# A change to a kernel

A Trainium2 kernel in raw Bass. Each change is traced through the code before it is run; then its result is given, and at the end why.

## The inputs

From the reference program:

~~~python
D_MODEL = 1024
BATCH = 1
SEQ = 1024
DEPTH = 1
D_MIX = D_MODEL
D_REC = D_MIX // 2
N_REC_BLOCKS = 8
REC_BLOCK = D_REC // N_REC_BLOCKS
CONV_WIDTH = 4
RGLRU_C = 8.0
D_ATT = D_MIX - D_REC
HEAD_DIM = 64
N_HEADS = D_ATT // HEAD_DIM
Q_BLOCK = 128
D_IN_PROJ = 2 * D_REC + 3 * D_ATT + N_HEADS
N_EXPERTS = 32
TOP_K = 4
D_EXPERT = D_MODEL
SWIGLU_LIMIT = 7.0
SWIGLU_ALPHA = 1.702
EXPERT_BLOCK = 128
EPS = 1e-6
kernel_name = "hybrid_rglru_fox_moe_layer"
_drawn_inputs = setup_inputs
def setup_inputs(seed: int = 0) -> dict:
    key = jax.random.key(seed)
    ks = jax.random.split(key, 24)
    f32 = jnp.float32
    L = DEPTH
    def nrm(k, shape, scale):
        return jax.random.normal(k, shape, f32) * scale
    a0 = jax.random.uniform(ks[9], (L, D_REC), f32, 0.9, 0.999)
    sig = a0 ** (1.0 / RGLRU_C)
    rg_lambda = jnp.log(sig) - jnp.log1p(-sig)
    return {
        "x": nrm(ks[0], (BATCH, SEQ, D_MODEL), 1.0),
        "ln1_w": 1.0 + nrm(ks[1], (L, D_MODEL), 0.02),
        "w_in": nrm(ks[2], (L, D_MODEL, D_IN_PROJ), D_MODEL ** -0.5),
        "conv_w": nrm(ks[3], (L, CONV_WIDTH, D_REC), CONV_WIDTH ** -0.5),
        "conv_b": nrm(ks[4], (L, D_REC), 0.02),
        "w_rg_a": nrm(ks[5], (L, N_REC_BLOCKS, REC_BLOCK, REC_BLOCK), REC_BLOCK ** -0.5),
        "b_rg_a": nrm(ks[6], (L, D_REC), 0.02),
        "w_rg_i": nrm(ks[7], (L, N_REC_BLOCKS, REC_BLOCK, REC_BLOCK), REC_BLOCK ** -0.5),
        "b_rg_i": nrm(ks[8], (L, D_REC), 0.02),
        "rg_lambda": rg_lambda,
        "b_forget": jax.random.uniform(ks[10], (L, N_HEADS), f32, 1.0, 4.0),
        "q_norm_w": 1.0 + nrm(ks[11], (L, HEAD_DIM), 0.02),
        "k_norm_w": 1.0 + nrm(ks[12], (L, HEAD_DIM), 0.02),
        "rec_out_norm_w": 1.0 + nrm(ks[13], (L, D_REC), 0.02),
        "attn_out_norm_w": 1.0 + nrm(ks[14], (L, D_ATT), 0.02),
        "w_out": nrm(ks[15], (L, D_MIX, D_MODEL), D_MIX ** -0.5),
        "ln2_w": 1.0 + nrm(ks[16], (L, D_MODEL), 0.02),
        "w_router": nrm(ks[17], (L, D_MODEL, N_EXPERTS), D_MODEL ** -0.5),
        "b_router": nrm(ks[18], (L, N_EXPERTS), 0.01),
        "w_gate_up": nrm(ks[19], (L, N_EXPERTS, D_MODEL, 2 * D_EXPERT), D_MODEL ** -0.5),
        "b_gate_up": nrm(ks[20], (L, N_EXPERTS, 2 * D_EXPERT), 0.02),
        "w_down": nrm(ks[21], (L, N_EXPERTS, D_EXPERT, D_MODEL), D_EXPERT ** -0.5),
        "b_down": nrm(ks[22], (L, N_EXPERTS, D_MODEL), 0.02),
    }
def setup_inputs(seed=0):
    import zlib
    import numpy as np
    out = dict(_drawn_inputs(seed))
    spreads = {}
    factors = {'b_rg_a': 4.714,
     'b_rg_i': 4.983,
     'q_norm_w': 2.759,
     'k_norm_w': 2.759,
     'b_gate_up': 6.825,
     'b_down': 7.832}
    for name, (base, spread) in spreads.items():
        noise = np.random.default_rng([zlib.crc32(name.encode()), seed]).standard_normal(out[name].shape)
        drawn = base * np.exp(spread * noise) if base else spread * noise
        out[name] = __import__('jax').numpy.asarray(drawn.astype(out[name].dtype))
    for name, factor in factors.items():
        out[name] = (out[name] * factor).astype(out[name].dtype)
    return out
~~~

## The kernel

This version passes the check below. Parts that the changes do not touch are left out, as marked.

~~~python
from contextlib import ExitStack
import concourse.bass as bass
from concourse import mybir
P = 128
D = 1024
S = 1024
T = S // P
KT = D // P
DR = 512
CT = DR // P
H, HD = 8, 64
TAPS = 4
E_, TOPK = 32, 4
CHUNK = 256
# ... lines 15 to 20 stand in the diff
EPS = 1e-6
LIMIT, ALPHA = 7.0, 1.702
F32, F32R, BF16, F16, I32, U32 = (mybir.dt.float32, mybir.dt.float32r, mybir.dt.bfloat16, mybir.dt.float16,
                                  mybir.dt.int32, mybir.dt.uint32)
ACT = mybir.ActivationFunctionType
ALU = mybir.AluOpType
AX = mybir.AxisListType
KIB = 1024
# ... lines 29 to 32 left out
        self.eng, self.sem, self.n = eng, sem, 0
# ... lines 34 to 37 left out
def stage_a(nc, m, a):
    with ExitStack() as ctx:
        def at(name, shape, dt, off):
            return nc.alloc_sbuf_tensor_at("A_" + name, shape, dt, offset=m.base + off)
        def sem(name):
            m.done_sems.append(nc.alloc_semaphore(name="A_" + name))
            return m.done_sems[-1]
        def psum(name, shape):
            return ctx.enter_context(nc.psum_tensor("A_" + name, shape, F32))
# ... lines 47 to 51 left out
        w_hi = [at(f"w_hi{i}", [P, KT, P], F32R, o + 4 * KIB * (3 + i)) for i in range(2)]
        w_lo = [at(f"w_lo{i}", [P, KT, P], F32R, o + 4 * KIB * (5 + i)) for i in range(2)]
# ... lines 54 to 102 left out
        w_in_s = [sem(f"w_in{i}") for i in range(3)]
# ... lines 104 to 113 left out
        tables, hi_s, mid_s, rest_s, rs_mm = (sem(n) for n in ("tables", "hi_s", "mid_s", "rest_s", "rs_mm"))
# ... lines 115 to 144 left out
        def _(pool):
# ... lines 146 to 171 left out
            for c in range(CT):
                for half in range(2):
                    lo, hi = half * HD, (half + 1) * HD
                    pool.dma_start(wa[lo:hi, c, :], a.w_rg_a[0, 2 * c + half]).then_inc(wblk_in, 16)
                    pool.dma_start(wi[lo:hi, c, :], a.w_rg_i[0, 2 * c + half]).then_inc(wblk_in, 16)
# ... lines 177 to 191 left out
        def _(act):
            step = Chain(act, act_step)
            def split_hi(n):
                act.wait_ge(w_in_s[n % 3], 16 * (n // 3 + 1))
                if n < 16:
                    if n >= 2:
                        act.wait_ge(proj_s, n - 1)
                    act.activation(w_hi[n % 2][:], w_st[n % 3][:], ACT.Copy).then_inc(whi_s, 1)
                else:
                    if n == 16:
                        act.wait_ge(rec_s, CT)
                    act.activation(v_hi[:, :, (n - 16) * P:(n - 15) * P], w_st[n % 3][:], ACT.Copy).then_inc(whi_s, 1)
            def squares(t):
# ... lines 205 to 207 left out
                act.activation(rscale[:], x_rows[:, t, :], ACT.Square, accum_out=ss[:, t:t + 1]).then_inc(squared, 1)
# ... lines 209 to 211 left out
            def h_part(g):
                half, k = g // KT, g % KT
                act.wait_ge(turned, g + 1)
                act.activation(h_hi[:, k, half * 512:(half + 1) * 512], p_g[g % 2][:, g // 2 % 2, :], ACT.Copy,
                               scale=ln1[:, k:k + 1]).then_inc(h_hi_s, 1)
# ... lines 217 to 233 left out
            def recur(c):
# ... lines 235 to 237 left out
                act.activation(rgate[:], p_g[0][:].rearrange("p a b -> p (a b)"), ACT.Sigmoid,
                               bias=b_a[:, c:c + 1]).then_inc(sig_s, 1)
                for b in range(2):
                    r, o_ = slice(b * HD, (b + 1) * HD), (b + 1) % 2 * HD
                    ins = act.activation(igate[r, :], p_g[1][o_:o_ + HD].rearrange("p a b -> p (a b)"), ACT.Sigmoid,
                                         bias=b_i[r, c:c + 1])
# ... lines 244 to 247 left out
                act.activation(rgate[:], rgate[:], ACT.Tanh, scale=decay_pos[:, c:c + 1]).then_inc(tanh_s, 1)
# ... lines 249 to 251 left out
            for n in range(16):
# ... lines 253 to 256 left out
                if n < 8 and n % 2 == 0:
# ... lines 258 to 260 left out
                    act.activation(u_pad[:, TAPS - 1:TAPS - 1 + S], pin, ACT.Copy).then_inc(u_s, 1)
                    if n == 0:
# ... lines 263 to 267 left out
                        act.activation(zexp[:, 0:CT], zabs[:, 0:CT], ACT.Exp, scale=-1.0).then_inc(lam_exp, 1)
# ... lines 269 to 276 left out
                else:
# ... lines 278 to 280 left out
                    act.activation(m.qk[:, j, :], pin, ACT.Copy).then_inc(qk_s, 1)
# ... lines 282 to 292 left out
                    if j == 1:
                        act.wait_ge(lam_abs, 2)
                        act.activation(zexp, zabs, ACT.Exp, scale=-1.0).then_inc(lam_exp, 1)
# ... lines 296 to 322 left out
        def _(dve):
            step = Chain(dve, dve_step)
            def split_lo(n):
                dve.wait_ge(whi_s, n + 1)
                hi = w_hi[n % 2][:] if n < 16 else v_hi[:, :, (n - 16) * P:(n - 15) * P]
                lo = w_lo[n % 2][:] if n < 16 else v_lo[:, :, (n - 16) * P:(n - 15) * P]
                dve.tensor_tensor(lo, w_st[n % 3][:], f32(hi), ALU.subtract).then_inc(wlo_s, 1)
# ... lines 330 to 475 left out
        def _(pe):
# ... lines 477 to 534 left out
            def gates(c):
# ... lines 536 to 541 left out
                for half in range(2):
                    for g, w in enumerate((wa, wi)):
                        for b in range(2):
                            r, o_ = slice(b * HD, (b + 1) * HD), (b + g) % 2 * HD
# ... lines 546 to 590 left out
            for t in range(T):
                if t >= 4:
                    pe.wait_ge(v_act, t - 3)
                for k in range(KT):
                    r = slice(t * P, (t + 1) * P)
                    o_ = p_in[(t // 2) % 2][:, t % 2, :]
# ... lines 597 to 603 left out
def stage_b(nc, m, a):
    with ExitStack() as ctx:
        def at(name, shape, dt, off):
            return nc.alloc_sbuf_tensor_at("B_" + name, shape, dt, offset=m.base + off)
        def sem(name):
            return ctx.enter_context(nc.semaphore("B_" + name))
        c_key = at("c_key", [P, H, S], F32, 0)
        wide = [at(f"wide{i}", [P, S], F32, (48 + 4 * i) * KIB) for i in range(3)]
# ... lines 612 to 620 left out
        p_t = ctx.enter_context(nc.psum_tensor("B_p_t", [P, S], F32))
        p_o = [ctx.enter_context(nc.psum_tensor(f"B_p_o{i}", [P, DR], F32)) for i in range(2)]
# ... lines 623 to 631 left out
        blocks = [(T - 1 - q, q) for q in range(T // 2)]
# ... lines 633 to 668 left out
        def _(pe):
# ... lines 670 to 679 left out
            def score_pair(n):
# ... lines 681 to 693 left out
                for e in range(2):
                    pe.matmul(p_s[e][:, L - P:L], m.ident_b[:], m.mask_b[:], start=False, stop=True,
                              skip_group_check=True).then_inc(score_mm, 1)
# ... lines 697 to 718 left out
            def weigh(u, side):
# ... lines 720 to 726 left out
                for b in range(i + 1):
                    for e in range(2):
                        ins = pe.matmul(p_o[0][e * HD:(e + 1) * HD, o:o + P], m.v[:, b, (h + e) * HD:(h + e + 1) * HD],
                                        turned_of(n + e)[:, b * P:(b + 1) * P], start=b == 0, stop=b == i,
                                        skip_group_check=True)
# ... lines 732 to 769 left out
        def _(act):
# ... lines 771 to 775 left out
            def exps(n):
                L = P * (where(n)[0] + 1)
                act.wait_ge(neg_s, n + 1)
                act.activation(tile_of(n)[:, 0:L], tile_of(n)[:, 0:L], ACT.Exp, bias=neg_top[:, n:n + 1],
                               accum_out=m.row_sum[:, n:n + 1]).then_inc(exp_s, 1)
# ... lines 781 to 827 left out
        def _(dve):
# ... lines 829 to 834 left out
            def subtract(n):
# ... lines 836 to 845 left out
                dve.tensor_tensor_reduce(out=tile_of(n)[:, 0:L], in0=p_s[n % 2][:, 0:L], in1=c_key[:, h, 0:L],
                                         scale=1.0, scalar=-3.0e38, op0=ALU.subtract, op1=ALU.max,
                                         accum_out=top[:, n:n + 1]).then_inc(score_s, 1)
# ... lines 849 to 910 left out
def stage_c(nc, m, a):
    with ExitStack() as ctx:
        def at(name, shape, dt, off):
            return nc.alloc_sbuf_tensor_at("C_" + name, shape, dt, offset=m.base + off)
        def sem(name):
            return ctx.enter_context(nc.semaphore("C_" + name))
# ... lines 917 to 931 left out
        p_o = [ctx.enter_context(nc.psum_tensor(f"C_p_o{i}", [P, D], F32)) for i in range(2)]
# ... lines 933 to 989 left out
        def _(act):
# ... lines 991 to 1004 left out
            for t in range(T):
# ... lines 1006 to 1019 left out
                act.activation(h2t[t % 2][:, 4:8, :].rearrange("p k n -> p (k n)"), p_m[1][:], ACT.Copy).then_inc(h2t_s, 1)
        @block.vector
        def _(dve):
            step = Chain(dve, dve_step)
            for c in range(CT):
                dve.wait_ge(mix_hi_s, c + 1)
                dve.tensor_tensor(mix_lo[:, c, :], m.rec[:, c, :], f32(mix_hi[:, c, :]), ALU.subtract).then_inc(mix_lo_s, 1)
            for half in range(2):
# ... lines 1028 to 1032 left out
                if half == 0:
                    for i in range(2):
                        k = KT - 2 + i
                        dve.wait_ge(wo_hi_s, i + 1)
                        dve.tensor_tensor(m.wo_lo[:, k, :], wo_raw[:, k, :], f32(m.wo_hi[:, k, :]),
                                          ALU.subtract).then_inc(wo_lo_s, 1)
                for c in range(CT):
                    dve.wait_ge(mix_hi_s, CT + 4 * half + c + 1)
                    dve.tensor_tensor(mix_lo[:, CT + c, r], m.att[:, c, r], f32(mix_hi[:, CT + c, r]),
                                      ALU.subtract).then_inc(mix_lo_s, 1)
# ... lines 1043 to 1074 left out
        def _(pe):
            def part(t, ks):
                r = slice(t * P, (t + 1) * P)
                for half in range(2):
                    w = slice(half * 512, (half + 1) * 512)
                    for k in ks:
                        if t == 0 and k < CT:
                            pe.wait_ge(mix_lo_s, k + 1)
                        o_ = p_o[t % 2][:, w]
# ... lines 1084 to 1140 left out
def stage_d(nc, m, a):
# ... lines 1142 to 1144 left out
    TK = T * TOPK
    NG = TK // GROUP
    UP = 2.0 ** 15
    with ExitStack() as ctx:
        place = [16 * NSLOT * KIB]
        gaps = [(112 * KIB, 124 * KIB), (144 * KIB, 152 * KIB)]
        def at(name, shape, dt):
            n = 2 if dt == F16 else 4
            for s_ in shape[1:]:
                n *= s_
            off = place[0]
            for lo, hi in gaps:
                if off < hi and off + n > lo:
                    off = hi
            place[0] = off + -(-n // 64) * 64
            assert place[0] <= 186 * KIB - 8 * KIB or off >= 181 * KIB or place[0] <= 180 * KIB
            return nc.alloc_sbuf_tensor_at("D_" + name, shape, dt, offset=m.base + off)
        def sem(name):
            return ctx.enter_context(nc.semaphore("D_" + name))
# ... lines 1164 to 1168 left out
        kind, share, upto, start = (at(n, [P, NV, E_], F32) for n in ("kind", "share", "upto", "start"))
# ... lines 1170 to 1199 left out
        def _(sp):
# ... lines 1201 to 1204 left out
            for q in range(NSLOT):
                sp.dma_start(m.w_st[q][:], weights_of(a, e, q)).then_inc(m.w_in[q], 16)
# ... lines 1207 to 1219 left out
        def _(act):
# ... lines 1221 to 1223 left out
            act.activation(m.bias[:], p_b[:, 0:24, :].rearrange("p j e -> p e j"), ACT.Copy).then_inc(bias_s, 1)
        @block.vector
        def _(dve):
            step = Chain(dve, dve_step)
            dve.tensor_tensor(ex[:], m.top8[:, :, 0:TOPK], m.top8[:, :, 0:1].to_broadcast([P, T, TOPK]),
                              ALU.subtract).then_inc(gap_s, 1)
# ... lines 1230 to 1293 left out
            step(dve.tensor_tensor(ex_lo[:], ex_q, ex_hi[:], ALU.subtract))
            for g in range(NG):
                dve.tensor_tensor(val_gate[:, g, 0], one_hi[:, g], spread(ex_hi[:], SLOTB), ALU.mult)
                dve.tensor_tensor(val_gate[:, g, 1], one_hi[:, g], spread(ex_lo[:], SLOTB), ALU.mult).then_inc(gate_s, 1)
# ... lines 1298 to 1303 stand in the diff
                                          op0=ALU.mult, op1=ALU.add))
        @block.tensor
        def _(pe):
            for t in range(T):
# ... lines 1308 to 1333 left out
NSLOT = 6
# ... lines 1335 to 1338 left out
    else:
        src = a.w_down[0][bass.ds(e, 1), :, (q - 4) * n:(q - 3) * n]
    return src.rearrange("o (k p) n -> p (o k) n", p=P)
# ... lines 1342 to 1347 stand in the diff
    NC = 12
    NG = 8
    CW = 256
    RI = 4
    NP = 4
    FREE = 2
    def slot(c):
        return (c // 4) * 2 + c % 2 if c < NG else 4 + (c - NG) // 2
    def part(c):
        return (c // 2) % 2 if c < NG else c % 2
    with ExitStack() as ctx:
        def at(name, shape, dt, off):
            return nc.alloc_sbuf_tensor_at(tag + "_" + name, shape, dt, offset=m.base + off)
        def sem(name):
            return ctx.enter_context(nc.semaphore(tag + "_" + name))
        w_st = m.w_st if fast else [at(f"w_st{i}", [P, KT, 2 * CW], F32, 16 * KIB * i) for i in range(NSLOT)]
        o = 16 * NSLOT
        if fast:
            w_hi = [at(f"w_hi{i}", [P, KT, CW], F16, (o + 4 * i) * KIB) for i in range(RI)]
            w_lo = [at(f"w_lo{i}", [P, KT, CW], F16, (o + 4 * (RI + i)) * KIB) for i in range(RI)]
        o += 8 * RI
        if fast:
            x_hi, x_lo = (at(n, [P, KT, CHUNK], F16, (o + 4 * i) * KIB) for i, n in enumerate(("x_hi", "x_lo")))
        else:
# ... lines 1372 to 1377 stand in the diff
        gate, sig, up = ([at(f"{n}{i}", [P, 2, CHUNK], F32, (168 + 4 * q + 2 * i) * KIB) for i in range(2)]
                         for q, n in enumerate(("gate", "sig", "up")))
        bias = at("bias", [P, 24], F32, 180 * KIB)
# ... lines 1381 to 1387 stand in the diff
        ln2 = at("ln2", [P, KT], F32, 180 * KIB + 576)
        ln2_peak = at("ln2_peak", [P, 1], F32, 180 * KIB + 640)
        p_g, p_u, p_d, p_t = ([ctx.enter_context(nc.psum_tensor(f"{tag}_{n}{i}", [P, 2, 256], F32)) for i in range(2)]
                              for n in ("p_g", "p_u", "p_d", "p_t"))
        w_in = m.w_in if fast else [sem(f"w_in{i}") for i in range(NSLOT)]
        hi_s, lo_s, gu_mm, d_mm = sem("hi_s"), sem("lo_s"), sem("gu_mm"), sem("d_mm")
        gate_s, up_s, yt_s, y_rows_s = sem("gate_s"), sem("up_s"), sem("yt_s"), sem("y_rows_s")
        sig_s, prod_s, a_s = sem("sig_s"), sem("prod_s"), sem("a_s")
        x_mm, x_hi_s, x_lo_s, y_mm = sem("x_mm"), sem("x_hi_s"), sem("x_lo_s"), sem("y_mm")
        gathered, scattered = m.gathered if fast else sem("gathered"), sem("scattered")
        bias_s, gates_s, idx_s = sem("bias_s"), sem("gates_s"), sem("idx_s")
        restored = sem("restored")
        cleared, gone_s, warm_s = sem("cleared"), sem("gone_s"), sem("warm_s")
# ... lines 1401 to 1412 stand in the diff
                    body(i, CHUNK)
                return
            lo = 0
            for v, w in enumerate(WIDTHS):
                hi = eng.value_load(m.bounds[0:1, v:v + 1], min_val=0, max_val=ITEMS - 1)
                with eng.If(hi > lo):
                    with eng.Fori(lo, hi) as i:
                        body(i, w)
                    eng.nop()
                lo = hi
        def expert(eng, i):
            return eng.value_load(m.items[0:1, bass.ds(i, 1)], min_val=0, max_val=E_ - 1)
# ... lines 1425 to 1434 left out
        def _(sp):
            def load(e, q):
                sp.dma_start(w_st[q][:], weights_of(a, e, q)).then_inc(w_in[q], 16)
            if fast:
                sp.dma_start(ln2[:], a.ln2_w[0].rearrange("(p k) -> p k", k=KT)).then_inc(ln2_in, 16)
            n_items = count(sp)
            def run():
                if fast:
                    e1 = expert(sp, 1)
                    sp.wait_ge(lo_s, 3)
                    load(e1, 0)
                    sp.wait_ge(lo_s, 4)
                    load(e1, 1)
                else:
# ... lines 1449 to 1474 stand in the diff
                sp.sem_inc(gone_s, 1)
            if_any(sp, n_items, run)
        @block.gpsimd
        def _(pool):
            def gather(i, k):
                pool.tensor_copy(idx_in[:], m.rows_in[:, bass.ds(i * NB, NB)]).then_inc(idx_s, 1)
                pool.wait_ge(idx_s, k)
                pool.sem_inc(gone_s, 1)
# ... lines 1483 to 1486 left out
            def send(i):
                pool.wait_ge(y_rows_s, FREE + NP * i + 2)
                pool.sem_inc(gone_s, 1)
# ... lines 1490 to 1493 left out
            n_items = count(pool)
            def run():
# ... lines 1496 to 1498 left out
                if fast:
                    pool.sem_inc(cleared, 1)
                    pool.sem_inc(idx_s, 1)
                    pool.sem_inc(gone_s, 1)
# ... lines 1503 to 1512 left out
                pool.memset(y_t[:], 0.0).then_inc(yt_s, FREE)
                pool.wait_ge(yt_s, FREE)
                pool.memset(y_rows[:], 0.0).then_inc(y_rows_s, FREE)
                pool.wait_ge(y_rows_s, FREE)
                pool.sem_inc(gate_s, FREE)
                pool.sem_inc(up_s, FREE)
                pool.wait_ge(x_mm, NP)
                pool.wait_ge(gathered, 16 * NB)
                gather(1, 2)
                def body(i, w):
                    send(i)
                    pool.tensor_copy(gates[:], m.gates[:, bass.ds(i * NB, NB)]).then_inc(gates_s, 1)
                    pool.wait_ge(x_mm, NP * (i + 2))
# ... lines 1526 to 1530 left out
                by_class(pool, n_items, body)
                send(n_items)
                pool.wait_ge(gathered, 16 * NB * (n_items + 2))
                pool.wait_ge(scattered, 16 * NB * (n_items + 1))
                pool.sem_inc(gone_s, 1)
            if_any(pool, n_items, run)
# ... lines 1537 to 1543 stand in the diff
                n = min(w - b * P, P)
                act.activation((x_hi if fast else x_f)[:, k0:k0 + 4, b * P:b * P + n],
                               p_t[g % 2][:].rearrange("p a (b n) -> p (a b) n", n=P)[:, :, 0:n], ACT.Copy, scale=SX
                               ).then_inc(x_hi_s, x_step(w))
            def y_part(i, j, nb):
                act.wait_ge(y_mm, NP * i + (j + 2) % NP + 1)
# ... lines 1550 to 1552 left out
                for b in range(nb):
                    ins = act.activation(y_rows[:, b, j * CW:(j + 1) * CW], p_t[j % 2][:, b, :], ACT.Copy,
                                         scale=gates[:, b:b + 1])
                ins.then_inc(y_rows_s, 1)
            n_items = count(act)
            def run():
                for g in range(NP):
                    x_part(0, g, CHUNK)
                    if fast and g == 1:
                        act.wait_ge(w_in[slot(0)], 16)
                        split_hi(0)
                if fast:
                    for c in range(1, RI):
                        act.wait_ge(w_in[slot(c)], 16)
                        split_hi(c)
                def body(i, w):
                    def sigmoid(j):
                        act.wait_ge(gate_s, FREE + NP * i + j + 1)
                        act.activation(sig[j % 2][:, :, 0:w], gate[j % 2][:, :, 0:w], ACT.Sigmoid, scale=ALPHA / S1
                                       ).then_inc(sig_s, 1)
                    def y_bias(j):
# ... lines 1574 to 1593 stand in the diff
                        x_part(i + 1, g, w)
                    for j in range(NP):
# ... lines 1596 to 1601 stand in the diff
            if_any(act, n_items, run)
        @block.vector
# ... lines 1604 to 1622 stand in the diff
                dve.wait_ge(x_hi_s, NP * i + x_step(w) * (g + 1))
                b = g // 2
                n = min(w - b * P, P)
                for h in range(2):
                    q = 4 * (g % 2) + 2 * h
                    r = (slice(None), slice(q, q + 2), slice(b * P, b * P + n))
                    ins = dve.scalar_tensor_tensor(out=x_lo[r], in0=p_t[g % 2][:, h, :].rearrange("p (b n) -> p b n", n=P)[:, :, 0:n],
                                                   scalar=SX, in1=x_hi[r], op0=ALU.mult, op1=ALU.subtract)
                ins.then_inc(x_lo_s, x_step(w))
            n_items = count(dve)
            def run():
# ... lines 1634 to 1639 stand in the diff
                        split_lo(c + 1, c, True)
                def body(i, w):
                    e = expert(dve, i)
                    dve.wait_ge(yt_s, FREE + NP * i)
                    of_expert = m.bias[:, bass.ds(e, 1), :].rearrange("p o j -> p (o j)")
                    dve.tensor_scalar(bias[:, 0:8], of_expert[:, 0:8], S1, None, ALU.mult)
                    dve.tensor_scalar(bias[:, 8:16], of_expert[:, 8:16], 1.0, S1, ALU.add, ALU.mult)
                    dve.tensor_copy(bias[:, 16:24], of_expert[:, 16:24]).then_inc(bias_s, 1)
                    def clip_gate(j):
                        if j == 0:
                            dve.wait_ge(bias_s, i + 1)
                        dve.wait_ge(gu_mm, NG * i + 2 * j + 1)
# ... lines 1652 to 1655 left out
                    def gate_times_sig(j):
                        dve.wait_ge(sig_s, NP * i + j + 1)
                        dve.tensor_tensor(gate[j % 2][:, :, 0:w], gate[j % 2][:, :, 0:w], sig[j % 2][:, :, 0:w],
                                          ALU.mult).then_inc(prod_s, 1)
                    def clip_up(j):
                        dve.wait_ge(gu_mm, NG * i + 2 * j + 2)
                        for h in range(2):
                            ins = dve.tensor_scalar(up[j % 2][:, h, 0:w], p_u[j % 2][:, h, 0:w],
                                                    bias[:, 8 + 2 * j + h:9 + 2 * j + h], S1 * (LIMIT + 1.0),
                                                    ALU.add, ALU.min)
                        ins.then_inc(up_s, 1)
                    def product(j):
                        dve.wait_ge(prod_s, NP * i + j + 1)
# ... lines 1669 to 1677 stand in the diff
                            clip_gate(j)
# ... lines 1679 to 1694 stand in the diff
                        ins.then_inc(judge_s, 1)
                        dve.wait_ge(judge_s, k)
                    dve.wait_ge(fold_s, 2 * (n_items + 1))
                    dve.wait_ge(ln2_in, 16)
                    judge(dve.tensor_scalar(total_all[:], total_all[:], 0.0, 0.0, ALU.mult, ALU.is_equal), 1)
                    judge(dve.tensor_reduce(out_of[:, 1:2], peak_min[:], AX.X, ALU.min), 2)
                    judge(dve.tensor_reduce(ln2_peak[:], ln2[:], AX.X, ALU.max, apply_absolute_value=True), 3)
# ... lines 1702 to 1708 stand in the diff
                    judge(dve.tensor_scalar(ln2_peak[0:1, :], p_g[0][0:1, 0, 0:1], 0.5, None, ALU.is_gt), 9)
                    judge(dve.tensor_tensor(m.n_redo[:], ln2_peak[0:1, :], m.n_items[:], ALU.mult), 10)
            if_any(dve, n_items, run)
        @block.tensor
        def _(pe):
            def turn_rows(i, g, w, free):
                if g == 0:
                    pe.wait_ge(gathered, 16 * NB * (i + 1))
                free()
                for q in range(4):
                    k = 4 * (g % 2) + q
                    ins = pe.transpose(p_t[g % 2][:, q // 2, (q % 2) * P:(q % 2 + 1) * P],
                                       rows[:, g // 2, k * P:(k + 1) * P], m.ident[:])
                ins.then_inc(x_mm, x_step(w))
            def turn_y(i, j, w):
                nb = blocks(w)
                if j < 2:
                    pe.wait_ge(yt_s, FREE + NP * i + j + 1)
                    pe.wait_ge(x_out_s, NP * (i + 1) + x_step(w) * (2 * nb - 1 + j))
                else:
                    pe.wait_ge(yt_s, FREE + NP * i + j - 3)
                    pe.wait_ge(y_rows_s, FREE + NP * i + j - 3)
                for b in range(nb):
                    for h in range(2):
                        ins = pe.transpose(p_t[j % 2][:, b, h * P:(h + 1) * P],
                                           y_t[:, 2 * j + h, b * P:(b + 1) * P], m.ident[:])
                ins.then_inc(y_mm, 1)
            n_items = count(pe)
            def run():
                for g in range(NP):
                    turn_rows(0, g, CHUNK, lambda: pe.wait_ge(x_out_s, g - 1) if g >= 2 else None)
                if fast:
                    for _ in range(12):
# ... lines 1742 to 1759 stand in the diff
                                ins = pe.matmul(banks[:, h, 0:w], staged(c)[:, k, h * P:(h + 1) * P], x[:, k, 0:w],
                                                start=h == 0 and k == 0, stop=k == KT - 1, skip_group_check=True)
                        if k1 == KT:
                            ins.then_inc(gu_mm if c < NG else d_mm, 1)
                    pe.wait_ge(x_out_s, NP * (i + 1))
                    for c in range(NG):
                        j = c // 2
                        pe.wait_ge(gate_s if c % 2 == 0 else up_s, NP * i + j + 1)
# ... lines 1768 to 1774 stand in the diff
                        if c < 2:
# ... lines 1776 to 1804 stand in the diff
                if fast:
                    pe.wait_ge(bad_s, 1)
                    pe.matmul(p_g[0][0:1, 0, 0:1], ln2_peak[:], ln2_peak[:], start=True, stop=True).then_inc(bad_mm, 1)
            if_any(pe, n_items, run)
class Memory:
    pass
def build(nc, a, stages="ABCDEF"):
# ... lines 1812 to 1814 left out
    def at(name, shape, dt, off):
        return nc.alloc_sbuf_tensor_at(name, shape, dt, offset=m.base + off)
# ... lines 1817 to 1834 left out
    NI = ITEMS + 1
    o = 188 * KIB
    m.bias = at("bias", [P, E_, 24], F32, o)
    m.rows_in = at("rows_in", [P, NB * NI], U32, o + 3 * KIB)
    m.rows_out = at("rows_out", [P, NB * NI], U32, o + 3 * KIB + 512)
    m.gates = at("gates", [P, NB * NI], F32, o + 4 * KIB)
    m.items = at("items", [1, NI + 1], I32, o + 4 * KIB + 512)
# ... lines 1842 to 1847 stand in the diff
        for s_ in shape[1:]:
            n *= s_
        off = place[0]
        place[0] += -(-n // 64) * 64
# ... lines 1852 to 1880 left out
    with ExitStack() as ctx:
        m.w_st = [at(f"E_w_st{q}", [P, KT, 512], F32, 16 * KIB * q) for q in range(NSLOT)]
        m.w_in = [ctx.enter_context(nc.semaphore(f"E_w_in{q}")) for q in range(NSLOT)]
# ... lines 1884 to 1907 left out
~~~

## The check

Each version is built for the chip and then run in the instruction-level simulator with its race detector on. The run must end, and the outputs must be finite and agree with the reference within bounds. A version can fail by a data race, a semaphore race, a deadlock, NaN or inf, wrong values, a read of memory that it has not written, or a refusal by the build. The simulator fills memory that was never written with NaN and refuses most reads of bytes that still belong to an earlier tile. The race detector takes semaphore waits and drains, with what follows from them, as order. Queue order serves between TensorE's matmuls and transposes, except in the row-tile case below; on another engine it does not order a compute instruction's write after an earlier compute instruction's read, whatever the distance. It also counts as data races, when nothing orders them, two engines on one PSUM bank and 32-partition quadrant, reads included; two matmuls from different row tiles of one tiling mode into one bank and quadrant; and two Pool instructions in which different Q7 cores both read or both write the same 16 partitions, the cores being counted from each operand's start partition. A wait on an engine's compute instruction covers its earlier compute instructions. Most reads of SBUF or PSUM bytes last written under another tensor's name are refused, padding included.

## Change 1, to the kernel above

~~~diff
--- before.py
+++ after.py
@@ -15,6 +15,7 @@
 NB = CHUNK // P
 WIDTHS = (256, 192, 184, 176, 168, 160, 152, 144, 136, 128, 112, 96)
 NV = len(WIDTHS)
+HALVES = 144
 GROUP = 8
 FINE = 8
 ITEMS = E_ + TOPK * S // CHUNK
@@ -1298,6 +1299,9 @@
             step(dve.tensor_tensor(sums_f[:], ids_f[:], m.spare[:].rearrange("p a b -> p (a b)"), ALU.min))
             step(dve.tensor_copy(m.rows_out[:], sums_f[:]))
             step(dve.tensor_copy(m.bounds[:], upto[0:1, :, E_ - 1]))
+            last_wide = WIDTHS.index(HALVES)
+            step(dve.scalar_tensor_tensor(out=m.n_wide[:], in0=upto[0:1, NV - 1, E_ - 1:E_], scalar=-1.0,
+                                          in1=upto[0:1, last_wide, E_ - 1:E_], op0=ALU.add, op1=ALU.min))
             dve.wait_ge(gate_mm, 1)
             step(dve.tensor_scalar(low_part[:], p_gate[:, 1, :], 1.0 / UP, None, ALU.mult))
             step(dve.scalar_tensor_tensor(out=m.gates[:], in0=p_gate[:, 0, :], scalar=1.0 / UP, in1=low_part[:],
@@ -1342,6 +1346,7 @@
 def stage_e(nc, m, a, fast):
     SW, SX = (2.0 ** 8, 2.0 ** 4) if fast else (1.0, 2.0 ** 12)
     S1 = SW * SX
+    SA = 2.0 ** 10
     LOW = 2.0 ** -2
     LN_LOW, LN_HIGH = 2.0 ** -6, 100.0
     tag = "E" if fast else "G"
@@ -1372,6 +1377,8 @@
             x_f = at("x_f", [P, KT, CHUNK], F32, o * KIB)
         o += 8
         a_f = at("a_f", [P, KT, CHUNK], F32, o * KIB)
+        if fast:
+            a_hi, a_lo = (at(n, [P, KT, CHUNK], F16, (o + 4 * i) * KIB) for i, n in enumerate(("a_hi", "a_lo")))
         rows = at("rows", [P, NB, D], F32, 144 * KIB)
         y_t = at("y_t", [P, KT, CHUNK], F32, 152 * KIB)
         y_rows = at("y_rows", [P, NB, D], F32, 160 * KIB)
@@ -1381,7 +1388,7 @@
         gates = at("gates", [P, NB], F32, 180 * KIB + 128)
         idx_in = at("idx_in", [P, NB], U32, 180 * KIB + 192)
         idx_out = at("idx_out", [P, NB], U32, 180 * KIB + 256)
-        total, total_all, peak, peak_min = (at(n, [P, NG], F32, 181 * KIB + 64 * i)
+        total, total_all, peak, peak_min = (at(n, [P, NC], F32, 181 * KIB + 64 * i)
                                             for i, n in enumerate(("total", "total_all", "peak", "peak_min")))
         warm = at("warm", [P, 1], F32, 180 * KIB + 704)
         out_of = at("out_of", [P, 4], F32, 180 * KIB + 512)
@@ -1401,12 +1408,16 @@
         peak_s, fold_s, ln2_in, judge_s, bad_s, bad_mm = (sem(n) for n in (
             "peak_s", "fold_s", "ln2_in", "judge_s", "bad_s", "bad_mm"))
         x_out_s = x_lo_s if fast else x_hi_s
+        down_hi_s, down_lo_s, down_peak_s, act_s, act_hi_s = (sem(n) for n in (
+            "down_hi_s", "down_lo_s", "down_peak_s", "act_s", "act_hi_s"))
         def staged(c):
             return w_st[slot(c)][:, :, part(c) * CW:(part(c) + 1) * CW]
         def blocks(w):
             return -(-w // P)
         def x_step(w):
             return NP // (2 * blocks(w))
+        def halves(w):
+            return fast and w >= HALVES
         def by_class(eng, n_items, body):
             if not fast:
                 with eng.Fori(0, n_items) as i:
@@ -1449,26 +1460,48 @@
                     e0 = expert(sp, 0)
                     for q in range(NSLOT):
                         load(e0, q)
-                with sp.Fori(0, n_items - 1) as i:
-                    e_next = expert(sp, i + 1)
-                    if fast:
-                        e_later = expert(sp, i + 2)
-                        sp.wait_ge(lo_s, NG * i + 7)
-                        load(e_next, 2)
-                        sp.wait_ge(lo_s, NG * i + 8)
-                        load(e_next, 3)
-                        sp.wait_ge(lo_s, NG * i + NG + 3)
-                        load(e_later, 0)
-                        sp.wait_ge(lo_s, NG * i + NG + 4)
-                        load(e_later, 1)
-                    else:
+                def load_up(i, e_next):
+                    sp.wait_ge(lo_s, NG * i + 7)
+                    load(e_next, 2)
+                    sp.wait_ge(lo_s, NG * i + 8)
+                    load(e_next, 3)
+                def load_later(i):
+                    e_later = expert(sp, i + 2)
+                    sp.wait_ge(lo_s, NG * i + NG + 3)
+                    load(e_later, 0)
+                    sp.wait_ge(lo_s, NG * i + NG + 4)
+                    load(e_later, 1)
+                def load_down(i, e_next):
+                    sp.wait_ge(down_lo_s, NP * i + 2)
+                    load(e_next, 4)
+                    sp.wait_ge(down_lo_s, NP * i + 4)
+                    load(e_next, 5)
+                if fast:
+                    n_wide = sp.value_load(m.n_wide[0:1, 0:1], min_val=0, max_val=ITEMS - 1)
+                    with sp.If(n_wide > 0):
+                        with sp.Fori(0, n_wide) as i:
+                            e_next = expert(sp, i + 1)
+                            load_up(i, e_next)
+                            load_down(i, e_next)
+                            load_later(i)
+                        sp.nop()
+                    with sp.If(n_items - 1 > n_wide):
+                        with sp.Fori(n_wide, n_items - 1) as i:
+                            e_next = expert(sp, i + 1)
+                            load_up(i, e_next)
+                            load_later(i)
+                            load_down(i, e_next)
+                        sp.nop()
+                else:
+                    with sp.Fori(0, n_items - 1) as i:
+                        e_next = expert(sp, i + 1)
                         for q, c in enumerate((2, 3, 6, 7)):
                             sp.wait_ge(gu_mm, NG * i + c + 1)
                             load(e_next, q)
-                    sp.wait_ge(d_mm, NP * i + 2)
-                    load(e_next, 4)
-                    sp.wait_ge(d_mm, NP * i + 4)
-                    load(e_next, 5)
+                        sp.wait_ge(d_mm, NP * i + 2)
+                        load(e_next, 4)
+                        sp.wait_ge(d_mm, NP * i + 4)
+                        load(e_next, 5)
                 once, ahead = sp.snap(16 * n_items), sp.snap(16 * n_items + 16)
                 for q in range(NSLOT):
                     sp.wait_ge(w_in[q], ahead if fast and q < 2 else once)
@@ -1537,7 +1570,7 @@
         @block.scalar
         def _(act):
             def split_hi(c):
-                act.activation(w_hi[c % RI][:], staged(c % NG), ACT.Copy, scale=SW).then_inc(hi_s, 1)
+                act.activation(w_hi[c % RI][:], staged(c), ACT.Copy, scale=SW).then_inc(hi_s if c < NG else down_hi_s, 1)
             def x_part(i, g, w):
                 act.wait_ge(x_mm, NP * i + x_step(w) * (g + 1))
                 k0, b = 4 * (g % 2), g // 2
@@ -1574,20 +1607,35 @@
                         if j == 0:
                             act.wait_ge(bias_s, i + 1)
                         act.wait_ge(d_mm, NP * i + j + 1)
+                        if fast and not halves(w) and j % 2 == 1:
+                            act.sem_inc(down_lo_s, 2)
                         for h in range(2):
                             ins = act.activation(y_t[:, 2 * j + h, 0:w], p_d[j % 2][:, h, 0:w], ACT.Identity,
-                                                 bias=bias[:, 16 + 2 * j + h:17 + 2 * j + h], scale=1.0 / S1 / S1)
+                                                 bias=bias[:, 16 + 2 * j + h:17 + 2 * j + h],
+                                                 scale=1.0 / SW / SA if halves(w) else 1.0 / S1 / S1)
                         ins.then_inc(yt_s, 1)
+                    def activated_hi(j):
+                        act.wait_ge(act_s, NP * i + j + 1)
+                        act.activation(a_hi[:, 2 * j:2 * j + 2, 0:w], up[j % 2][:, :, 0:w], ACT.Copy, scale=SA / S1 / S1
+                                       ).then_inc(act_hi_s, 1)
+                    def next_hi(c):
+                        act.wait_ge(w_in[slot(c)], 16 * (i + 2))
+                        split_hi(c)
                     act.wait_ge(warm_s, i + 1)
                     act.activation(warm[:], warm[:], ACT.Sigmoid).then_inc(warm_s, 1)
                     for c in range(NG):
                         if c % 2 == 1:
                             sigmoid(c // 2)
                         act.wait_ge(gu_mm, NG * i + c + 1)
-                        if fast:
+                        if halves(w):
+                            act.wait_ge(w_in[slot(c + RI)], 16 * (i + 1))
+                            split_hi(c + RI)
+                            if c % 2 == 1:
+                                activated_hi(c // 2)
+                        elif fast:
                             cc = c + RI
                             act.wait_ge(w_in[slot(cc % NG)], 16 * (i + cc // NG + 1))
-                            split_hi(cc)
+                            split_hi(cc % NG)
                         if c < 2:
                             y_part(i, 2 + c, NB)
                     for g in range(2 * blocks(w)):
@@ -1596,6 +1644,8 @@
                         y_bias(j)
                         if j >= 2:
                             y_part(i, j - 2, blocks(w))
+                        if halves(w):
+                            next_hi(j)
                 by_class(act, n_items, body)
                 y_part(n_items, 2, NB)
                 y_part(n_items, 3, NB)
@@ -1604,19 +1654,20 @@
         def _(dve):
             def split_lo(k, c, first=False):
                 def largest():
-                    dve.tensor_reduce(peak[:, c % NG:c % NG + 1], w_hi[c % RI][:, :, 0:8], AX.XY, ALU.max,
-                                      apply_absolute_value=True).then_inc(peak_s, 1)
-                dve.wait_ge(hi_s, k)
+                    dve.tensor_reduce(peak[:, c:c + 1], w_hi[c % RI][:, :, 0:8], AX.XY, ALU.max,
+                                      apply_absolute_value=True).then_inc(peak_s if c < NG else down_peak_s, 1)
+                dve.wait_ge(hi_s if c < NG else down_hi_s, k)
                 if first:
                     largest()
-                dve.scalar_tensor_tensor(out=w_lo[c % RI][:], in0=staged(c % NG), scalar=SW, in1=w_hi[c % RI][:],
+                dve.scalar_tensor_tensor(out=w_lo[c % RI][:], in0=staged(c), scalar=SW, in1=w_hi[c % RI][:],
                                          op0=ALU.mult, op1=ALU.subtract,
-                                         accum_out=total[:, c % NG:c % NG + 1]).then_inc(lo_s, 1)
+                                         accum_out=total[:, c:c + 1]).then_inc(lo_s if c < NG else down_lo_s, 1)
                 if not first:
                     largest()
-            def fold(k):
+            def fold(k, wide):
                 dve.wait_ge(fold_s, 2 * k)
                 dve.wait_ge(peak_s, NG * k)
+                dve.wait_ge(down_peak_s, NP * (k + 1) if wide else NP)
                 dve.tensor_tensor(total_all[:], total_all[:], total[:], ALU.add).then_inc(fold_s, 1)
                 dve.tensor_tensor(peak_min[:], peak_min[:], peak[:], ALU.min).then_inc(fold_s, 1)
             def x_part(i, g, w):
@@ -1634,6 +1685,8 @@
                 if fast:
                     dve.memset(total_all[:], 0.0).then_inc(fold_s, 1)
                     dve.memset(peak_min[:], 1.0).then_inc(fold_s, 1)
+                    dve.memset(total[:, NG:NC], 0.0).then_inc(down_peak_s, 2)
+                    dve.memset(peak[:, NG:NC], 1.0).then_inc(down_peak_s, 2)
                     for g in range(NP):
                         x_part(0, g, CHUNK)
                     for c in range(RI):
@@ -1669,9 +1722,15 @@
                         dve.wait_ge(up_s, FREE + NP * i + j + 1)
                         if j == 0:
                             dve.wait_ge(d_mm, NP * i)
-                        dve.scalar_tensor_tensor(out=a_f[:, 2 * j:2 * j + 2, 0:w], in0=up[j % 2][:, :, 0:w],
+                        dve.scalar_tensor_tensor(out=up[j % 2][:, :, 0:w] if halves(w) else a_f[:, 2 * j:2 * j + 2, 0:w],
+                                                 in0=up[j % 2][:, :, 0:w],
                                                  scalar=S1 * (1.0 - LIMIT), in1=gate[j % 2][:, :, 0:w],
-                                                 op0=ALU.max, op1=ALU.mult).then_inc(a_s, 1)
+                                                 op0=ALU.max, op1=ALU.mult).then_inc(act_s if halves(w) else a_s, 1)
+                    def activated_lo(j):
+                        dve.wait_ge(act_hi_s, NP * i + j + 1)
+                        dve.scalar_tensor_tensor(out=a_lo[:, 2 * j:2 * j + 2, 0:w], in0=up[j % 2][:, :, 0:w],
+                                                 scalar=SA / S1 / S1, in1=a_hi[:, 2 * j:2 * j + 2, 0:w],
+                                                 op0=ALU.mult, op1=ALU.subtract).then_inc(a_s, 1)
                     for c in range(NG):
                         j = c // 2
                         if c % 2 == 0:
@@ -1679,16 +1738,27 @@
                         else:
                             clip_up(j)
                             product(j)
-                        if fast:
+                        if halves(w):
+                            cc = c + RI
+                            split_lo(NG * i + cc + 1 if cc < NG else NP * i + cc - NG + 1, cc)
+                            if c % 2 == 1:
+                                activated_lo(j)
+                        elif fast:
                             if c == NG - RI:
-                                fold(i + 1)
+                                fold(i + 1, False)
                                 dve.wait_ge(fold_s, 2 * (i + 2))
-                            split_lo(NG * i + c + RI + 1, c + RI)
+                            split_lo(NG * i + c + RI + 1, (c + RI) % NG)
                         if c % 2 == 0:
                             gate_times_sig(j)
+                    if halves(w):
+                        fold(i + 1, True)
+                        dve.wait_ge(fold_s, 2 * (i + 2))
                     if fast:
                         for g in range(2 * blocks(w)):
                             x_part(i + 1, g, w)
+                    if halves(w):
+                        for c in range(RI):
+                            split_lo(NG * (i + 1) + c + 1, c, True)
                 by_class(dve, n_items, body)
                 if fast:
                     def judge(ins, k):
@@ -1702,7 +1772,7 @@
                     judge(dve.tensor_scalar(out_of[:, 2:3], ln2_peak[:], LN_HIGH, None, ALU.is_gt), 4)
                     judge(dve.tensor_scalar(out_of[:, 3:4], ln2_peak[:], LN_LOW, None, ALU.is_lt), 5)
                     judge(dve.tensor_reduce(out_of[:, 0:1], total_all[:], AX.X, ALU.add), 6)
-                    judge(dve.tensor_scalar(out_of[:, 0:1], out_of[:, 0:1], NG - 0.5, None, ALU.is_lt), 7)
+                    judge(dve.tensor_scalar(out_of[:, 0:1], out_of[:, 0:1], NC - 0.5, None, ALU.is_lt), 7)
                     judge(dve.tensor_scalar(out_of[:, 1:2], out_of[:, 1:2], LOW, None, ALU.is_lt), 8)
                     dve.tensor_reduce(ln2_peak[:], out_of[:], AX.X, ALU.add).then_inc(bad_s, 1)
                     dve.wait_ge(bad_mm, 1)
@@ -1742,18 +1812,19 @@
                         pe.matmul(p_u[1][:].rearrange("p a n -> p (a n)"), m.ident_b[:],
                                   m.ident_b[:].unsqueeze(1).to_broadcast([P, 4, P]), start=True, stop=True)
                 def body(i, w):
-                    def split_chunk(c, banks):
+                    def split_chunk(c, banks, hi, lo, k0=0, k1=KT):
                         for h in range(2):
-                            for k in range(KT):
+                            for k in range(k0, k1):
                                 o_ = banks[:, h, 0:w]
                                 wh = w_hi[c % RI][:, k, h * P:(h + 1) * P]
                                 wl = w_lo[c % RI][:, k, h * P:(h + 1) * P]
-                                pe.matmul(o_, wh, x_hi[:, k, 0:w], start=h == 0 and k == 0, stop=False,
+                                pe.matmul(o_, wh, hi[:, k, 0:w], start=h == 0 and k == 0, stop=False,
                                           skip_group_check=True)
-                                pe.matmul(o_, wh, x_lo[:, k, 0:w], start=False, stop=False, skip_group_check=True)
-                                ins = pe.matmul(o_, wl, x_hi[:, k, 0:w], start=False, stop=k == KT - 1,
+                                pe.matmul(o_, wh, lo[:, k, 0:w], start=False, stop=False, skip_group_check=True)
+                                ins = pe.matmul(o_, wl, hi[:, k, 0:w], start=False, stop=k == KT - 1,
                                                 skip_group_check=True)
-                        ins.then_inc(gu_mm, 1)
+                        if k1 == KT:
+                            ins.then_inc(gu_mm if c < NG else d_mm, 1)
                     def whole_chunk(c, banks, x, k0=0, k1=KT):
                         for h in range(2):
                             for k in range(k0, k1):
@@ -1768,7 +1839,7 @@
                         banks = (p_g if c % 2 == 0 else p_u)[j % 2]
                         if fast:
                             pe.wait_ge(lo_s, NG * i + c + 1)
-                            split_chunk(c, banks)
+                            split_chunk(c, banks, x_hi, x_lo)
                         else:
                             pe.wait_ge(w_in[slot(c)], 16 * (i + 1))
                             whole_chunk(c, banks, x_f)
@@ -1776,29 +1847,31 @@
                             turn_y(i, 2 + c, CHUNK)
                     for g in range(2):
                         turn_rows(i + 1, g, w, lambda: pe.wait_ge(y_rows_s, FREE + NP * i + 1 + g))
-                    for j in range(4):
-                        c = NG + j
-                        if j < 2:
-                            pe.wait_ge(w_in[slot(c)], 16 * (i + 1))
-                            pe.wait_ge(yt_s, NP * i + j + 1)
-                        if j == 0:
-                            pe.wait_ge(a_s, NP * i + 3)
-                            whole_chunk(c, p_d[0], a_f, 0, 6)
-                            pe.wait_ge(w_in[slot(c + 1)], 16 * (i + 1))
-                            pe.wait_ge(yt_s, NP * i + 2)
-                            whole_chunk(c + 1, p_d[1], a_f, 0, 6)
-                            pe.wait_ge(a_s, NP * i + 4)
-                            whole_chunk(c, p_d[0], a_f, 6, KT)
-                            for g in range(2, 2 * blocks(w)):
-                                turn_rows(i + 1, g, w, lambda: pe.wait_ge(x_out_s, NP * (i + 1) + g - 1))
-                        elif j == 1:
-                            whole_chunk(c, p_d[1], a_f, 6, KT)
+                    def down(j, k0=0, k1=KT):
+                        if halves(w):
+                            split_chunk(NG + j, p_d[j % 2], a_hi, a_lo, k0, k1)
                         else:
-                            pe.wait_ge(w_in[slot(c)], 16 * (i + 1))
-                            pe.wait_ge(yt_s, NP * i + j + 1)
-                            whole_chunk(c, p_d[j % 2], a_f)
-                        if j >= 2:
-                            turn_y(i, j - 2, w)
+                            whole_chunk(NG + j, p_d[j % 2], a_f, k0, k1)
+                    def down_lo_sy(j):
+                        if halves(w):
+                            pe.wait_ge(down_lo_s, NP * i + j + 1)
+                        else:
+                            pe.wait_ge(w_in[slot(NG + j)], 16 * (i + 1))
+                        pe.wait_ge(yt_s, NP * i + j + 1)
+                    down_lo_sy(0)
+                    pe.wait_ge(a_s, NP * i + 3)
+                    down(0, 0, 6)
+                    down_lo_sy(1)
+                    down(1, 0, 6)
+                    pe.wait_ge(a_s, NP * i + 4)
+                    down(0, 6, KT)
+                    for g in range(2, 2 * blocks(w)):
+                        turn_rows(i + 1, g, w, lambda: pe.wait_ge(x_out_s, NP * (i + 1) + g - 1))
+                    down(1, 6, KT)
+                    for j in range(2, NP):
+                        down_lo_sy(j)
+                        down(j)
+                        turn_y(i, j - 2, w)
                 by_class(pe, n_items, body)
                 turn_y(n_items, 2, CHUNK)
                 turn_y(n_items, 3, CHUNK)
@@ -1842,6 +1915,7 @@
     m.bounds = at("bounds", [1, NV], I32, o + 5 * KIB)
     m.n_items = m.bounds[:, NV - 1:NV]
     m.n_redo = at("n_redo", [1, 1], I32, o + 5 * KIB + 64)
+    m.n_wide = at("n_wide", [1, 1], I32, o + 5 * KIB + 128)
     place = [112 * KIB]
     def table(name, shape, dt):
         n = {F32: 4, U32: 4, BF16: 2, F16: 2}[dt]
~~~

### Trace

1. The hunks in order.
- `HALVES = 144`: a constant.
- Stage D: a DVE step writes `m.n_wide` from `upto`.
- `SA = 2.0 ** 10`: a scale.
- `a_hi`, `a_lo`: F16 views on the bytes of `a_f`, fast stage only.
- `total`, `total_all`, `peak`, `peak_min`: widened from `NG` (8) to `NC` (12) columns.
- Five semaphores and `halves(w)` added.
- SP: a wide loop and a narrow loop; slots 4 and 5 now wait on `down_lo_s`.
- ACT: `split_hi` picks its semaphore; `activated_hi`, `next_hi` and a `sem_inc` of `down_lo_s` added.
- DVE: `split_lo`, `fold`, memsets, `product` into `up`, `activated_lo` and a tail of splits for wide items.
- The judge threshold becomes `NC - 0.5`.
- PE: `split_chunk` takes operands and a k range; `down` and `down_lo_sy` added.
- `m.n_wide`: [1,1] I32 at 193 KiB + 128.

2. Is `n_wide` the right count? `WIDTHS.index(144)` is 7, and entries 0..7 are exactly those with `w >= HALVES`. `bounds` takes `upto[0:1, :, E_ - 1]`, so column 7 is the number of wide items. The step gives min(n_items - 1, wide), with [1,1] operands on partition 0, inside the `step` chain beside `bounds`. Wide items come first in `by_class`, so counts such as 4i+j+1 on `act_s` work. `bounds` takes 48 bytes, `n_redo` sits at +64 and `n_wide` at +128, so these three do not meet. The allocations in the omitted lines of `build` cannot be checked.

3. Space. Twelve F32 columns are 48 bytes at a 64-byte pitch. `a_hi` is 8·256·2 = 4 KiB, `a_lo` the next 4 KiB, together the 8 KiB of `a_f`. No growth collides.

4. SP, item 0 wide. `load_up` waits for `lo_s` 7 and 8: slot 2 holds chunks 4 and 6, slot 3 holds 5 and 7. `load_down` waits for `down_lo_s` 2 and 4: slot 4 holds chunks 8 and 9, slot 5 holds 10 and 11. `load_later` waits for `lo_s` 11 and 12: chunks 0..3 of item 1. DVE produces them in that order: chunks 4..7, then 8..11, then the tail. A narrow item does next chunks 0..3 in its loop and frees slot 4 at `d_mm`, which matches the other order. Does the last wide item hang on `next_hi`? It needs `w_in[0] >= 16*(n+1)`; the early `e1` load and `load_later(n-2)` give that count, the same as `ahead`. With n = 1 the `e1` load gives 32.

5. `down_lo_s` has two incrementers; can a wait be met by the wrong one? Wide items add 4 each from DVE. The first narrow item m starts at 4m. ACT adds 2 after `d_mm >= 4m+2` and 2 after 4m+4. PE's last wide `down_lo_sy` waited for 4m before those matmuls, so ACT's increments follow every DVE one. SP's 4m+2 means that chunks 8 and 9 have been read. The question closes on `act.wait_ge(d_mm, NP * i + j + 1)` just above the `sem_inc`.

6. Ring `w_hi[c % 4]`, wide. At c = 0 ACT waits for `gu_mm` 8i+1 and writes chunk 4 over chunk 0; PE has read chunk 0. At c = 7 chunk 11 goes over 7. `next_hi(0)` follows `d_mm` 4i+1 and overwrites chunk 8. Is DVE's late `largest()` read ordered before the overwrite? For chunks 4..7 it runs at DVE trips 0..3. At ACT trip 4 the last `sigmoid(1)` waited for `clip_gate(1)` of DVE trip 2, after trip 0; at trip 5 `sigmoid(2)` waits for `clip_gate(2)` of DVE trip 4, after trips 1 to 3. For chunks 8..11 it runs in trips 4..7. `down(0, 6, KT)` waits for `a_s` 4i+4, the increment of `activated_lo(3)` in trip 7, issued after `split_lo(11)`; every `d_mm` of the item follows it. Chunks 0..3 use `first=True`, so the read precedes `lo_s`. `w_lo` follows through `hi_s` or `down_hi_s`.

7. Counts in `fold`. `peak_s` enters item i at 8i+4 and gets 4 from chunks 4..7, giving 8(i+1); the tail adds 4 afterward. In a narrow item the fold sits at c == 4, also at 8(i+1). `down_peak_s` starts at 2+2 = 4 and reaches 4(i+2) at the wide fold: `NP * (k + 1)` with k = i+1. The narrow wait of 4 is already met, and the preceding wide fold has ordered the real writes. `fold_s` is 2(i+1) before and 2(i+2) after, waited for before `total` and `peak` are rewritten. The memsets of columns 8..11 are ordered before trip 4 through `gate_s` then `sig_s`. An all-narrow run folds 0.0 and 1.0, harmless against finiteness and the 0.25 floor. The judge sums 12 ones against 11.5.

8. `up` reused in place. `product(j)` waits for `up_s` and `prod_s`, then raises `act_s`; ACT reads `up[j%2]` and raises `act_hi_s`; `activated_lo(j)` reads both. Does `clip_up(j+2)` race DVE's own earlier read? `activated_lo(0)` is in trip 1, `clip_gate(1)` in trip 2 raises `gate_s`, ACT's `sigmoid(1)` waits on that, and `gate_times_sig(1)` waits for `sig_s`. `clip_up(2)` is trip 5, so a wait orders it. For `up[1]`, item i's trip 7 is followed by the next item's `sig_s` wait before trip 3. ACT's read is covered by `act_hi_s`.

9. `a_hi` over `a_f`. `product(0)` waits for `d_mm >= NP*i` before raising `act_s`, so neither ACT nor DVE writes while PE reads the former item. The first narrow item writes `a_f[:, :, 0:w]` behind the same wait and PE reads only `0:w`, so no byte is read under the older name.

10. Does the wide tail deadlock? DVE ends its loop, folds, and does `x_part` g = 0..3. Parts 2 and 3 need PE's `turn_rows` after `down(0)`, which needs `a_s` 4i+4, `down_lo_s` 4i+1 and x_part 0; all precede. ACT does its x parts, then `y_bias(0)`, `next_hi(0)`. At j = 2 `y_part(i, 0)` waits for `turn_y(i, 0)`, whose `x_out_s` need is 4(i+1)+3, done by DVE before the tail, and whose `down(2)` needs `down_lo_s` 4i+3 and `yt_s` 4i+3. Nothing PE or ACT needs here comes from the tail splits. PE's next chunk 0 waits for `lo_s` 8(i+1)+1, which the tail supplies after `next_hi(0)`. No cycle.

11. PSUM. `p_d` is [P,2,256] F32, one bank. `start=h == 0 and k == 0` clears the bank's bits once; h = 1 then overwrites on clear bits, and k = 6, 7 accumulate with `start=False`, as the Trainium skill's PSUM page describes for groups sharing a bank. `a_s` 4i+3 covers k = 0..5. Banks are freed through `yt_s` as before, and narrow items keep both `w_in` waits.

12. Numbers. The activation is at most 7·8 = 56; times 1024 gives 57344, below the fp16 maximum of 65504. `up` carries S1², removed by `SA / S1 / S1`; weights carry SW, so `1.0 / SW / SA` restores the output. Three fp16 products mirror the gate path. Down weights near 1/32 scale to about 8, far over `LOW`. All operands of `activated_hi`, `activated_lo` and `product` are SBUF, and the PE pairs of `split_chunk` are F16 with F16.

13. The non-fast stage: `halves` is False, `a_hi` is never named, and SP keeps its `gu_mm` and `d_mm` waits. `staged(c)` equals the old `staged(c % NG)` for c < 8.

14. Weighing. No fault was found. The riskiest access is ACT's `next_hi` overwrite of `w_hi` against DVE's late `largest()`, closed by `pe.wait_ge(a_s, NP * i + 4)` before `down(0, 6, KT)`. The residual risks are the unseen placement around `n_wide` and the builder's register use. The forecast is a pass.

Verdict before the run: it passes the check (chance of passing: 84 in 100).

### Result

The version passed the check. It also gave the right result on a Trainium2 chip.

## Why change 1 passed

A near version failed with a data race:

~~~text
RaceCondition: Single-core race (core 0)
WRITE(E_w_hi0_5826) without proper synchronization with prior op READ(E_w_hi0_5826) which is DVE instruction #732, but this WRITE is only synchronized with DVE instructions through #731.
Prior Instruction I-9557 : DVE TensorReduce out=[dt.float32@E_peak_5854_set:[[12, 128], [1, 1]]] in=[dt.float16@E_w_hi0_5826_set:[[2048, 128], [256, 8], [1, 8]]] op=AluOpType.max axis=AxisListType.XY apply_absolute_value=True  update:S[E_peak_s]++1
[cut]
~~~

From that version to this one:

~~~diff
--- before.py
+++ after.py
@@ -1759,5 +1759,5 @@
                     if halves(w):
                         for c in range(RI):
-                            split_lo(NG * (i + 1) + c + 1, c)
+                            split_lo(NG * (i + 1) + c + 1, c, True)
                 by_class(dve, n_items, body)
                 if fast:
~~~

The easiest place to break is the tail that a wide item now runs after its loop: `split_lo(NG * (i + 1) + c + 1, c, True)` for chunks 0..3 of the next item. `True` makes `largest()` read `w_hi[c]` before the `scalar_tensor_tensor` that raises `lo_s`. PE waits for `lo_s` before chunk 0 and then raises `gu_mm`. ACT waits for that `gu_mm` before `split_hi` puts chunk 4 into `w_hi[0]`. A wait on an engine's compute instruction covers its earlier compute instructions (the check's text), so this chain also covers the peak read.

Without `True` the read follows the `lo_s` instruction. The message fits. The prior op is a DVE `TensorReduce` from `E_w_hi0` into `E_peak` raising `E_peak_s`, which `largest()` does only for `c < NG`. It is DVE #732, and the write is ordered only through #731, likely the split that raised `lo_s`. The pair is likely chunk 0's peak read and ACT's chunk 4 write, because the version differs only in this argument.

Late `largest()` calls inside the loop are safe for another reason. For chunks 4..7, `sigmoid` waits on `gate_s` from a later DVE trip. For chunks 8..11, every `d_mm` follows `a_s` 4i+4, raised after the last split.

The trace in hindsight. The outcome was reached by the right cause. Step 6 decided it: "Chunks 0..3 use `first=True`, so the read precedes `lo_s`" is the very line the near version lacked. Step 14 named a neighbouring risk instead, `next_hi` over chunks 8..11, which step 6 also closes correctly.

The recounts hold: `peak_s` 8(i+1) and `down_peak_s` 4(i+2) at the wide fold, `x_out_s` 4(i+1)+3 for `turn_y(i, 0)`, and 56·1024 = 57344.

Step 2 left the `build` placements around `n_wide` open, and the pass settles them for this check. Step 12's bound of 7 on the gate rests on the left-out lines of `clip_gate`. Outputs agreed on the test's inputs and on the chip.

When a split is moved next to the point where another engine reuses the same ring slot, check for each read of that slot whether it is issued before the instruction whose semaphore the overwriter's chain waits on; a read issued after it needs a later wait that covers it, which may be one made for other data, as `gate_s` and `a_s` are here.
